# A change to a kernel

A Trainium2 kernel in raw Bass. Each change is traced through the code before it is run; then its result is given, and at the end why.

## The inputs

From the reference program:

~~~python
D_MODEL = 1024
BATCH = 1
SEQ = 1024
DEPTH = 2
A_HEADS = 4
A_QK_DIM = 64
A_V_DIM = 2 * A_QK_DIM
A_QK_COLS = A_HEADS * 2 * A_QK_DIM
A_WIDTH = A_HEADS * A_V_DIM
ROPE_THETA = 500000.0
ROPE_DIM = A_QK_DIM // 4
Q_BLOCK = 128
NEG_INF = -1e30
C_WIDTH = 512
CONV_WIDTH = 3
R_HEADS = 4
R_QK_DIM = 64
R_V_DIM = 2 * R_QK_DIM
R_QK_COLS = R_HEADS * R_QK_DIM
R_WIDTH = R_HEADS * R_V_DIM
R_CHUNK = 128
RET_THETA = 10000.0
N_BRANCH = 3
BRANCH_WIDTH = 512
EPS = 1e-6
SPLIT_SIZES = (A_QK_COLS, A_QK_COLS, A_WIDTH, A_WIDTH,
               C_WIDTH, C_WIDTH, C_WIDTH, C_WIDTH,
               R_QK_COLS, R_QK_COLS, R_WIDTH, R_WIDTH,
               N_BRANCH * D_MODEL)
IN_COLS = sum(SPLIT_SIZES)
D_MIX = D_MODEL
CONV_WIDTH_2 = D_MIX // 4
CONV_GROUPS = 4
CONV_K = 31
MLA_HEADS = 8
MLA_NOPE = 64
MLA_ROPE = 32
MLA_QK = MLA_NOPE + MLA_ROPE
MLA_V = 64
MLA_WIDTH = MLA_HEADS * MLA_V
Q_LORA = 768
KV_LORA = 256
ROPE_THETA_2 = 10000.0
SG_HEADS = 4
SG_CHUNK = 128
def setup_inputs(seed=0):
    out = dict(first_inputs(seed))
    for name, value in second_inputs(seed + 1).items():
        if name != "x":
            out[name + "_2"] = value
    return out
def setup_inputs(seed=0):
    import zlib
    import numpy as np
    out = dict(_drawn_inputs(seed))
    spreads = {}
    factors = {'attn_subln_g': 8.0,
     'final_norm_g': 3.452,
     'conv_b_2': 4.823,
     'conv_ln_g_2': 35.232,
     'conv_ln_b_2': 64.0,
     'conv_pw_b_2': 45.36,
     'q_norm_g_2': 4.593,
     'qk_q_g_2': 5.279,
     'qk_k_g_2': 4.459,
     'sg_ln_g_2': 64.0,
     'sg_ln_b_2': 200.0,
     'sg_b_2': 6.468,
     'branch_norm_g_2': 5.282}
    for name, (base, spread) in spreads.items():
        noise = np.random.default_rng([zlib.crc32(name.encode()), seed]).standard_normal(out[name].shape)
        drawn = base * np.exp(spread * noise) if base else spread * noise
        out[name] = __import__('jax').numpy.asarray(drawn.astype(out[name].dtype))
    for name, factor in factors.items():
        out[name] = (out[name] * factor).astype(out[name].dtype)
    return out
~~~

## The kernel

This version passes the check below. Parts that the changes do not touch are left out, as marked.

~~~python
from contextlib import ExitStack
import numpy as np
import concourse.bass as bass
from concourse import mybir
F32 = mybir.dt.float32
F32R = mybir.dt.float32r
BF16 = mybir.dt.bfloat16
ALU = mybir.AluOpType
ACT = mybir.ActivationFunctionType
AX_X = mybir.AxisListType.X
class Group:
    pass
P = 128
SEQ, D_MODEL, DEPTH = 1024, 1024, 2
KT = D_MODEL // P
NT = SEQ // P
HALF = SEQ // 2
EPS = 1e-6
NEG = -1e30
HEADS = 4
A_QK = 64
B1_TILES = 4
# ... lines 23 to 27 left out
PAD = CONV_K - 1
# ... lines 29 to 57 left out
def panels_of_block1():
    out = []
    for kind, h, half in all_pieces(B1_PRELUDE, B1_SLOTS, HEADS):
# ... lines 61 to 63 left out
    for t in range(B1_TILES):
        out += [(("cx", t), KT, P), (("cc", t), KT, P), (("cb", t), KT, P), (("cz", t), KT, P)]
    out += merge_panels(1)
    for pr in range(HEADS // 2):
        out += [(("rq", pr), KT, P), (("rk", pr), KT, P)]
        for h in (2 * pr, 2 * pr + 1):
            out += [(("rv", h), KT, P), (("rz", h), KT, P)]
    out += merge_panels(2)
# ... lines 72 to 77 stand in the diff
    return out
def panels_of_block2():
    out = []
# ... lines 81 to 88 left out
    for h in range(M_HEADS):
        out += [(("q", h), Q_LORA_T, M_QK), (("kv", h), KV_LORA_T, P)]
# ... lines 91 to 102 left out
def uses_of_block1():
    a = [("s", h, q, c) for h in range(HEADS) for q in range(NT) for c in (0, 1)]
    t = []
    a += [x[0] for x in merge_panels(0)]
# ... lines 107 to 118 stand in the diff
    a = []
    for c in (0, 1):
        a += [("g", c), ("a", c)]
# ... lines 122 to 135 left out
class Ring:
    def __init__(self, name, uses, sem, buffers=2):
        assert len(uses) % buffers == 0, (name, len(uses))
        self.n, self.buffers = len(uses), buffers
        self.at = {u: i for i, u in enumerate(uses)}
        self.filled_sem = sem(f"{name}_filled")
        self.drained_sem = [sem(f"{name}{b}_drained") for b in range(buffers)]
    def buf(self, use):
        return self.at[use] % self.buffers
    def filled(self, L, use, j=0):
        return self.filled_sem, L * self.n + self.at[use] + 1 + 2 * j
    def drained(self, L, use, j=0):
        u = self.at[use]
        return self.drained_sem[u % self.buffers], L * (self.n // self.buffers) + u // self.buffers + 1 + j
    def before(self, use):
        return self.at[use] >= self.buffers
    def room(self, L, use, j=0):
        u = self.at[use]
        return self.drained_sem[u % self.buffers], L * (self.n // self.buffers) + u // self.buffers + j
    def freed(self, use):
        return self.drained_sem[self.at[use] % self.buffers]
class Tally:
    def __init__(self, sem, per_layer, before=0):
        self.sem, self.per, self.before = sem, per_layer, before
    def upto(self, L, k):
        return self.sem, L * self.per + k + self.before
class Chain:
    def __init__(self, sem, per_layer, base=0):
        self.sem, self.per, self.k, self.L, self.base = sem, per_layer, 0, 0, base
    def step(self, eng, ins):
        ins.then_inc(self.sem, 1)
        self.k += 1
        eng.wait_ge(self.sem, self.L * self.per + self.k + self.base)
    def layer(self, L):
        self.k, self.L = 0, L
# ... lines 171 to 197 left out
class K:
# ... lines 199 to 202 left out
    swapr = 512
# ... lines 204 to 210 left out
def build(nc, per1, per2, x, w1, par1, lamv, finalg, w2, par2, pww, sgw, sgb, consts, ropes, out, xs):
    counts = {}
    with ExitStack() as top:
        def sem(name):
            return top.enter_context(nc.semaphore(name))
        def sb(name, shape, dt=F32):
            return top.enter_context(nc.sbuf_tensor(name, shape, dt))
        X = sb("X", [P, KT, SEQ])
        Hhi = sb("Hhi", [P, KT, SEQ], F32R)
        Hlo = sb("Hlo", [P, KT, SEQ], F32R)
# ... lines 221 to 229 left out
        psA = top.enter_context(nc.psum_tensor("psA", [P, 2, SEQ], F32))
        psT = top.enter_context(nc.psum_tensor("psT", [P, 2, SEQ], F32))
# ... lines 232 to 234 left out
        env.ropes, env.out, env.xs, env.X, env.Hhi, env.Hlo = ropes, out, xs, X, Hhi, Hlo
        env.stage, env.Whi, env.Wlo, env.ident, env.ones, env.identb = stage, Whi, Wlo, ident, ones, identb
        env.maskb, env.rope, env.epsc, env.psA, env.psT = maskb, rope, epsc, psA, psT
# ... lines 238 to 240 left out
def halves(ps, m=P, lo=0):
# ... lines 242 to 255 left out
def three_pass(pe, ps, whi, wlo, rhi, rlo, nk, M, begun, first=True, last=True, arrived=None,
               order=None):
# ... lines 258 to 272 left out
def weight_engines(block, s, w_dram, stage, Whi, Wlo, panels, the_runs, load_inputs):
# ... lines 274 to 286 left out
    def _(pool):
# ... lines 288 to 290 left out
        with pool.Fori(0, DEPTH) as L:
            for p0, pairs, sizes, off in the_runs:
                with pool.Fori(0, pairs) as i:
                    for b in (0, 1):
# ... lines 295 to 297 left out
                        pool.tensor_tensor(Whi[:, b, 0:n], stage[:, b, 0:n], s.credit[:, 0:1].broadcast_to([P, n]),
                                           ALU.add).then_inc(s.w_hi, 1)
                        pool.wait_ge(s.w_hi, L * NP + p0 + b + 1 + i * 2)
                        pool.tensor_tensor(Wlo[:, b, 0:n], stage[:, b, 0:n], Whi[:, b, 0:n].bitcast(F32),
                                           ALU.subtract).then_inc(s.w_split, 1)
def first_block(env, per, counts):
    nc, X, Hhi, Hlo, rope, ident, ones = env.nc, env.X, env.Hhi, env.Hlo, env.rope, env.ident, env.ones
    psA, psT, identb, maskb, epsc = env.psA, env.psT, env.identb, env.maskb, env.epsc
    SCALE = A_QK ** -0.5
    with ExitStack() as ctx:
        def sem(name):
            return ctx.enter_context(nc.semaphore("b1_" + name))
        def sb(name, shape, dt=F32):
            return ctx.enter_context(nc.sbuf_tensor("b1_" + name, shape, dt))
        Bhi = sb("Bhi", [P, B1_TILES, SEQ], F32R)
# ... lines 313 to 318 stand in the diff
        lamraw = sb("lamraw", [P, DEPTH, 4 * A_QK])
        lamt = sb("lamt", [P, 2 * A_QK])
        lam = sb("lam", [P, 6])
        gcol = sb("gcol", [P, 1])
        swapa = sb("swapa", [P, P])
        swapr = sb("swapr", [P, P])
# ... lines 325 to 331 left out
        A = Ring("b1A", a_uses, lambda n: ctx.enter_context(nc.semaphore(n)))
        T = Ring("b1T", t_uses, lambda n: ctx.enter_context(nc.semaphore(n)))
        tp, av, f = uses_of_attention(B1_PRELUDE, B1_SLOTS, HEADS)
# ... lines 335 to 354 left out
        rotated = Tally(sem("rotated"), 4 * HEADS)
        nmax = Tally(sem("nmax"), HEADS * NT)
        mixed = Tally(sem("mixed"), HEADS * NT)
        a_sq, a_rs, a_out = (Tally(sem(n), 2 * HEADS) for n in ("a_sq", "a_rs", "a_out"))
        b_hi, b_lo = (Tally(sem(n), 2 * HEADS + 2 * B1_TILES) for n in ("b_hi", "b_lo"))
        merged = Tally(sem("merged"), 2 * KT)
        c_out = Tally(sem("c_out"), B1_TILES)
        rk_scaled, r_rot = Tally(sem("rk_scaled"), HEADS // 2), Tally(sem("r_rot"), HEADS)
        r_sq, r_rs, r_out = (Tally(sem(n), HEADS) for n in ("r_sq", "r_rs", "r_out"))
        m_hi, m_lo = Tally(sem("m_hi"), KT), Tally(sem("m_lo"), KT)
# ... lines 365 to 367 left out
        AQ, AK, AVAL, Z = [wk[:, 0], wk[:, 4]], [wk[:, 1], wk[:, 5]], [wk[:, 2], wk[:, 6]], wk[:, 3]
        RAW = wk[:, 7]
        WT = X[:, 0:4].rearrange("p a b -> p (a b)").rearrange("p (k q) -> p k q", k=NT)
        PR = [[X[:, 4], X[:, 5]], [X[:, 6], X[:, 7]]]
# ... lines 372 to 378 stand in the diff
        ZE = rtab[:, K.zeta - K.dmask:K.decay - K.dmask].rearrange("p (h c) -> p h c", h=2)
        DEC = rtab[:, K.decay - K.dmask:]
        x_tiles = env.x.rearrange("(t p) d -> t p d", p=P)
        xs_v = env.xs.rearrange("j p n -> p j n")
        def by_chunk(ap):
            return ap.rearrange("p (n c) -> p n c", n=NT)
        def every_chunk(ap):
            return ap.unsqueeze(1).broadcast_to([ap.shape[0], NT, ap.shape[1]])
        def tile_of(ap, j):
# ... lines 388 to 393 stand in the diff
                sp.dma_start(dst[:], env.consts[:, k:k + P]).then_inc(consts_in, 16)
            sp.dma_start(wk[:, 0, 0:P], env.consts[:, K.mask:K.mask + P]).then_inc(mask_in, 16)
# ... lines 396 to 406 left out
        def _(pe):
            def panel(L, name, rhi, rlo, nk=KT, j=0, arrived=None):
                p = PAN1[name]
                pe.wait_ge(s.w_split, L * NP + p + 3 + j * 2)
                if name[0] == "out":
                    pe.wait_ge(*x_ready.upto(L + 1, name[1] - 1 + j * 2))
                    dst, done = psA[:, name[1] % 2], out_filled.sem
                else:
                    if A.before(name):
                        pe.wait_ge(*A.room(L, name, j))
                    dst, done = psA[:, A.buf(name)], A.filled_sem
                three_pass(pe, dst, env.Whi[:, p % 2], env.Wlo[:, p % 2], [rhi[:, k] for k in range(nk)],
                           [rlo[:, k] for k in range(nk)], nk, P, s.panel_begun, arrived=arrived).then_inc(done, 1)
# ... lines 420 to 424 left out
            def turn(dst, src, blocks):
                for i in range(blocks):
                    mm = pe.transpose(dst[:, i * P:(i + 1) * P], src[:, i * P:(i + 1) * P], ident[:])
                return mm
            def swap(L, use, raw, mat, raw_tile):
                pe.wait_ge(*A.drained(L, raw))
                if T.before(use):
                    pe.wait_ge(*T.room(L, use))
                full(psT[:, T.buf(use)], mat[:], raw_tile).then_inc(T.filled_sem, 1)
            def scores(L, h, q):
                for c in (0, 1):
# ... lines 436 to 440 left out
                    dst, rows = psA[:, A.buf(use)], slice(c * A_QK, (c + 1) * A_QK)
# ... lines 442 to 448 left out
            def piece(L, use):
# ... lines 450 to 470 left out
                mm.then_inc(F.filled_sem, 1)
            def values(L, h, g):
                pe.wait_ge(*TP.drained(L, (h, 4 * g + 3)))
                pe.wait_ge(*F.drained(L, ("vt", h, 1)))
                if AV.before((h, g)):
                    pe.wait_ge(*AV.room(L, (h, g)))
                for k in range(4 * g + 4):
                    c0 = max(0, k - 4 * g) * P
                    mm = pe.matmul(psAV[:, c0:], AVAL[h % 2][:, k * P:(k + 1) * P], WT[:, k, c0:],
                                   start=k == 0, stop=k == 4 * g + 3)
                mm.then_inc(AV.filled_sem, 1)
            def attention(L):
# ... lines 483 to 485 left out
                for h in range(HEADS):
                    for q in range(NT):
                        if q + 1 < NT:
                            scores(L, h, q + 1)
                        elif h + 1 < HEADS:
                            scores(L, h + 1, 0)
                        for use in pieces(B1_SLOTS, HEADS, h, q, 0):
                            piece(L, use)
                        if q == 4:
                            values(L, h, 0)
                        if q == 0 and h:
                            values(L, h - 1, 1)
                        if TP.before((h, q)):
                            pe.wait_ge(*TP.room(L, (h, q)))
                        pe.wait_ge(*mixed.upto(L, h * NT + q + 1))
                        turn(psTP, PR[q % 2][0], q + 1).then_inc(TP.filled_sem, 1)
                        for use in pieces(B1_SLOTS, HEADS, h, q, 1):
                            piece(L, use)
                values(L, HEADS - 1, 1)
                piece(L, ("ss", HEADS - 1, 1))
# ... lines 506 to 551 stand in the diff
                full(psT[:, T.buf(use)], ones[:], RSQ).then_inc(T.filled_sem, 1)
            pe.wait_ge(consts_in, 64)
            for t in range(NT):
# ... lines 555 to 557 left out
                turn(psA[:, t % 2], wk[:, 2 + t % 2], KT).then_inc(x_turned, 1)
            pe.wait_ge(setup, 1)
            with pe.Fori(0, DEPTH) as L:
                pe.wait_ge(*sq_added.upto(L, KT))
                full(psT[:, 0], ones[:], SQSUM).then_inc(summed.sem, 1)
                attention(L)
                merge(L, 0)
                for c in range(B1_TILES):
# ... lines 566 to 581 stand in the diff
                with pe.Fori(0, KT // 2) as jj:
                    for b in (0, 1):
                        panel(L, ("out", b), Hhi, Hlo, j=jj, arrived=arrived)
            pe.wait_ge(*sq_added.upto(DEPTH, KT))
            full(psT[:, 0], ones[:], SQSUM).then_inc(summed.sem, 1)
        @block.scalar
        def _(act):
            def root(L, use, dst, mean, done, cols=SEQ):
                act.wait_ge(*T.filled(L, use))
                act.activation(dst, psT[:, T.buf(use), 0:cols], ACT.Ln, bias=epsc[:, 0:1], scale=mean)\
                    .then_inc(T.freed(use), 1)
                act.wait_ge(*T.drained(L, use))
                act.activation(dst, dst, ACT.Exp, scale=-0.5).then_inc(done, 1)
            def take(L, use, dst, func=ACT.Copy, j=0):
                act.wait_ge(*A.filled(L, use, j))
                act.activation(dst, psA[:, A.buf(use)], func).then_inc(A.freed(use), 1)
            def exps(L, h, q):
                act.wait_ge(*nmax.upto(L, h * NT + q + 1))
                n = (q + 1) * P
                for c in (0, 1):
                    use = ("s", h, q, c)
                    act.activation(PR[q % 2][c][:, 0:n], psA[:, A.buf(use), 0:n], ACT.Exp,
                                   bias=negmax[:, q % 2, c:c + 1], scale=SCALE,
                                   accum_out=rowsum[:, q % 2, c:c + 1]).then_inc(A.freed(use), 1)
            def piece(L, use):
                kind, h, half = use
                c = slice(half * HALF, (half + 1) * HALF)
                if kind in ("q", "k", "v"):
                    act.wait_ge(*F.filled(L, use))
                    if kind != "q":
                        act.wait_ge(*rotated.upto(L, 4 * h + half + (1 if kind == "k" else 3)))
                    act.activation(RAW[:, c], psF, ACT.Copy).then_inc(F.freed(use), 1)
                elif kind == "z":
                    act.wait_ge(*F.filled(L, use))
                    if h:
                        act.wait_ge(*a_out.upto(L, 2 * h - 1 + half))
                    act.activation(Z[:, c], psF, ACT.Silu).then_inc(F.freed(use), 1)
# ... lines 619 to 628 left out
            def values(L, h, g):
                act.wait_ge(*AV.filled(L, (h, g)))
                if (h, g) != (0, 0):
                    act.wait_ge(*b_lo.upto(L, 2 * h + g))
                act.activation(TMP, psAV, ACT.Square).then_inc(a_sq.sem, 1)
            def attention(L):
# ... lines 635 to 638 left out
                for h in range(HEADS):
                    for q in range(NT):
# ... lines 641 to 652 left out
                        act.wait_ge(*TP.filled(L, (h, q)))
                        act.activation(WT[:, 0:q + 1, (q % 4) * P:(q % 4 + 1) * P],
                                       psTP[:, 0:(q + 1) * P].rearrange("p (k c) -> p k c", c=P),
                                       ACT.Copy).then_inc(TP.freed((h, q)), 1)
# ... lines 657 to 659 left out
                        for use in pieces(B1_SLOTS, HEADS, h, q, 1):
# ... lines 661 to 664 left out
                values(L, HEADS - 1, 1)
                piece(L, ("ss", HEADS - 1, 1))
                split(L, HEADS - 1, 1)
            def gates(L, i):
                with act.Fori(0, KT // 2) as jj:
                    for b in (0, 1):
                        use = ("gate", i, b)
# ... lines 672 to 677 stand in the diff
                    act.wait_ge(sq_added.sem, t - 1)
                act.activation(by_chunk(wk[:, 4 + t % 2]), X[:, :, t * P:(t + 1) * P], ACT.Square)\
                    .then_inc(sq_done.sem, 1)
            with act.Fori(0, DEPTH) as L:
# ... lines 682 to 686 left out
                act_step.step(act, act.activation(wk[:, 2], psT[:, 0], ACT.Ln, bias=epsc[:, 0:1],
                                                  scale=1.0 / D_MODEL))
                act.activation(wk[:, 2], wk[:, 2], ACT.Exp, scale=-0.5).then_inc(rstd.sem, 1)
                for j in range(KT):
                    act.wait_ge(*h_scaled.upto(L, j + 1))
                    act.activation(Hhi[:, j], X[:, j], ACT.Copy).then_inc(h_hi.sem, 1)
# ... lines 693 to 696 left out
                act.wait_ge(*rotated.upto(L, 4 * HEADS))
                act.dma_start(rope[:], env.ropes[1]).then_inc(rope_in.sem, 16)
                gates(L, 0)
                for c in range(B1_TILES):
                    if c:
                        act.wait_ge(*A.drained(L, ("cc", c - 1)))
                    take(L, ("cx", c), wk[:, 4])
                    if c:
                        act.wait_ge(*c_out.upto(L, c))
                    take(L, ("cb", c), wk[:, 5])
                    take(L, ("cz", c), wk[:, 6], ACT.Silu)
                    act.wait_ge(*c_out.upto(L, c + 1))
# ... lines 709 to 738 stand in the diff
                        act.wait_ge(*x_ready.upto(L + 1, jj * 2 + b - 1))
                        act.dma_start(wk[:, 4 + b], tile_of(xs_v, jj * 2 + b)).then_inc(x_back[b].sem, 16)
                        act.wait_ge(*x_ready.upto(L + 1, jj * 2 + b + 1))
                        act.wait_ge(*sq_added.upto(L + 1, jj * 2 + b - 1))
                        act.activation(wk[:, b], tile_of(X, jj * 2 + b), ACT.Square).then_inc(sq_done.sem, 1)
            act.wait_ge(*summed.upto(DEPTH, 1))
            act.activation(wk[:, 2], psT[:, 0], ACT.Ln, bias=epsc[:, 0:1], scale=1.0 / D_MODEL).then_inc(f_sum, 1)
# ... lines 746 to 748 left out
        def _(dve):
            def step(ins):
                dve_step.step(dve, ins)
            def rotate(L, use, raw, raw_tile, dst, done):
                dve.wait_ge(*A.drained(L, raw))
                step(dve.tensor_tensor(dst, raw_tile, rope[:, 0], ALU.mult))
                dve.wait_ge(*T.filled(L, use))
                dve.tensor_tensor(R_ROT, psT[:, T.buf(use)], rope[:, 1], ALU.mult).then_inc(T.freed(use), 1)
                dve.wait_ge(*T.drained(L, use))
                dve.tensor_tensor(dst, dst, R_ROT, ALU.add).then_inc(done, 1)
            def maxima(L, h, q):
                n = (q + 1) * P
                for c in (0, 1):
                    use = ("s", h, q, c)
                    dve.wait_ge(*A.filled(L, use))
# ... lines 764 to 774 left out
            def piece(L, use):
# ... lines 776 to 788 left out
                elif kind == "ss":
                    n = 2 * h + half
                    dve.wait_ge(*a_rs.upto(L, n + 1))
                    dve.scalar_tensor_tensor(out=TMP, in0=psAV, scalar=gcol[:, 0:1], in1=TMP, op0=ALU.mult,
                                             op1=ALU.mult).then_inc(AV.freed((h, half)), 1)
                    dve.wait_ge(*AV.drained(L, (h, half)))
                    dve.wait_ge(*F.drained(L, ("z", h, half)))
                    dve.tensor_tensor(TMP, TMP, Z[:, c], ALU.mult).then_inc(a_out.sem, 1)
            def split(L, h, half):
                c = slice(half * HALF, (half + 1) * HALF)
                dve.wait_ge(*b_hi.upto(L, 2 * h + half + 1))
                dve.tensor_tensor(Blo[:, h, c], TMP, Bhi[:, h, c].bitcast(F32), ALU.subtract)\
                    .then_inc(b_lo.sem, 1)
            def attention(L):
# ... lines 803 to 806 left out
                for h in range(HEADS):
                    for q in range(NT):
# ... lines 809 to 811 left out
                        elif h + 1 < HEADS:
# ... lines 813 to 816 left out
                        for after in (0, 1):
                            for use in pieces(B1_SLOTS, HEADS, h, q, after):
# ... lines 819 to 822 left out
                        for _, head, half in done:
                            split(L, head, half)
                piece(L, ("ss", HEADS - 1, 1))
# ... lines 826 to 833 stand in the diff
                        dve.wait_ge(*A.drained(L, ("gate", i, b), jj * 2))
                        if i == 0:
                            dve.tensor_tensor(tile_of(X, j), wk[:, b], psA[:, A.buf(use)], ALU.mult)\
                                .then_inc(A.freed(use), 1)
                        else:
                            dve.tensor_tensor(wk[:, 2 + b], wk[:, b], psA[:, A.buf(use)], ALU.mult)\
                                .then_inc(A.freed(use), 1)
# ... lines 841 to 875 stand in the diff
                               AX_X).then_inc(sq_added.sem, 1)
            dve.memset(upad[:, 0:2], 0.0).then_inc(dve_step.sem, 1)
            dve.memset(epsc[:], EPS).then_inc(dve_step.sem, 1)
# ... lines 879 to 881 left out
            for t in range(NT):
                dve.wait_ge(x_turned, t + 1)
                dve.tensor_copy(X[:, :, t * P:(t + 1) * P], by_chunk(psA[:, t % 2])).then_inc(x_ready.sem, 1)
# ... lines 885 to 891 left out
            with dve.Fori(0, DEPTH) as L:
# ... lines 893 to 918 left out
                for c in range(B1_TILES):
                    dve.wait_ge(*A.filled(L, ("cc", c)))
                    dve.wait_ge(*A.drained(L, ("cx", c)))
                    dve.tensor_tensor(upad[:, 2:], psA[:, A.buf(("cc", c))], wk[:, 4], ALU.mult)\
                        .then_inc(A.freed(("cc", c)), 1)
                    dve.wait_ge(*A.drained(L, ("cc", c)))
                    for k in range(3):
                        w = cur[:, C1.conv + 4 * k + c:C1.conv + 4 * k + c + 1]
                        if k == 0:
                            step(dve.tensor_scalar(wk[:, 7], upad[:, 0:SEQ], w, None, ALU.mult))
                        else:
                            step(dve.scalar_tensor_tensor(out=wk[:, 7], in0=upad[:, k:k + SEQ], scalar=w,
                                                          in1=wk[:, 7], op0=ALU.mult, op1=ALU.add))
                    dve.wait_ge(*A.drained(L, ("cb", c)))
                    step(dve.tensor_tensor(wk[:, 7], wk[:, 7], wk[:, 5], ALU.mult))
                    dve.wait_ge(*A.drained(L, ("cz", c)))
                    dve.tensor_tensor(wk[:, 7], wk[:, 7], wk[:, 6], ALU.mult).then_inc(c_out.sem, 1)
                    dve.wait_ge(*b_hi.upto(L, 8 + c + 1))
                    dve.tensor_tensor(Blo[:, c], wk[:, 7], Bhi[:, c].bitcast(F32), ALU.subtract)\
# ... lines 938 to 957 stand in the diff
                        dve.wait_ge(*out_filled.upto(L, jj * 2 + b + 1))
                        dve.wait_ge(*x_back[b].upto(L, jj * 16 + 16))
                        dve.tensor_tensor(tile_of(X, jj * 2 + b), psA[:, b], wk[:, 4 + b], ALU.add)\
                            .then_inc(x_ready.sem, 1)
                        dve.wait_ge(*sq_done.upto(L + 1, jj * 2 + b + 1))
                        dve.tensor_tensor(SQSUM, SQSUM, wk[:, b], ALU.add).then_inc(sq_added.sem, 1)
# ... lines 964 to 970 left out
def second_block(env, per, counts):
    nc, X, Hhi, Hlo, rope, ident, ones = env.nc, env.X, env.Hhi, env.Hlo, env.rope, env.ident, env.ones
    psA, psT, identb, maskb, epsc = env.psA, env.psT, env.identb, env.maskb, env.epsc
    SCALE = M_QK ** -0.5
    with ExitStack() as ctx:
        def sem(name):
            return ctx.enter_context(nc.semaphore("b2_" + name))
        def sb(name, shape, dt=F32):
            return ctx.enter_context(nc.sbuf_tensor("b2_" + name, shape, dt))
        wk = sb("wk", [P, 14, SEQ])
# ... lines 981 to 996 left out
        A = Ring("b2A", a_uses, lambda n: ctx.enter_context(nc.semaphore(n)))
        T = Ring("b2T", t_uses, lambda n: ctx.enter_context(nc.semaphore(n)))
# ... lines 999 to 1047 left out
        Q, KK, PR = [wk[:, 4], wk[:, 5]], [wk[:, 6], wk[:, 7]], [wk[:, 8], wk[:, 9]]
        QSQ, ROT, KROT = wk[:, 10], wk[:, 11], wk[:, 9]
        MSQ, MSUM = wk[:, 11], wk[:, 10]
        V = [ypad[:, 0, PAD:PAD + HALF], ypad[:, 0, PAD + HALF:]]
# ... lines 1052 to 1055 left out
        def by_chunk(ap):
            return ap.rearrange("p (n c) -> p n c", n=NT)
        def every_chunk(ap):
            return ap.unsqueeze(1).broadcast_to([ap.shape[0], NT, ap.shape[1]])
# ... lines 1060 to 1063 left out
        def head_rows(h):
            return slice((h % 2) * M_V, (h % 2 + 1) * M_V)
# ... lines 1066 to 1074 left out
        def _(pe):
            def panel(L, name, nk=KT, M=P, j=0, tiles=None, dst=None, done=None, first=True, last=True, arrived=None,
                      order=None):
                p = PAN2[name]
                pe.wait_ge(s.w_split, L * NP + p + 3 + j * 2)
                if dst is None:
                    if A.before(name):
                        pe.wait_ge(*A.room(L, name, j))
                    dst, done = psA[:, A.buf(name)], A.filled_sem
                tiles = tiles or range(nk)
                mm = three_pass(pe, dst, env.Whi[:, p % 2], env.Wlo[:, p % 2], [Hhi[:, k] for k in tiles],
                                [Hlo[:, k] for k in tiles], nk, M, s.panel_begun, first, last,
                                arrived, order)
                if done is not None:
                    mm.then_inc(done, 1)
# ... lines 1090 to 1094 left out
            def turn(dst, src, blocks):
                for i in range(blocks):
                    mm = pe.transpose(dst[:, i * P:(i + 1) * P], src[:, i * P:(i + 1) * P], ident[:])
                return mm
# ... lines 1099 to 1153 left out
            def values(L, h, g):
                rows = head_rows(h)
                pe.wait_ge(*TP.drained(L, (h, 4 * g + 3)))
                pe.wait_ge(*F.drained(L, ("vt", h, 0)))
                if AV.before((h, g)):
                    pe.wait_ge(*AV.room(L, (h, g)))
                for k in range(4 * g + 4):
                    c0 = max(0, k - 4 * g) * P
                    mm = pe.matmul(psAV[rows, c0:], V[h % 2][:, k * M_V:(k + 1) * M_V], WT[:, k, c0:],
                                   start=k == 0, stop=k == 4 * g + 3)
                mm.then_inc(AV.filled_sem, 1)
# ... lines 1165 to 1276 left out
        def _(act):
            def root(L, use, dst, mean, done, rows=slice(0, P)):
                act.wait_ge(*T.filled(L, use))
                act.activation(dst[rows], psT[rows, T.buf(use)], ACT.Ln, bias=epsc[rows, 0:1], scale=mean)\
                    .then_inc(T.freed(use), 1)
                act.wait_ge(*T.drained(L, use))
                act.activation(dst[rows], dst[rows], ACT.Exp, scale=-0.5).then_inc(done, 1)
            def take(L, use, dst, func=ACT.Copy):
                act.wait_ge(*A.filled(L, use))
                act.activation(dst, psA[:, A.buf(use)], func).then_inc(A.freed(use), 1)
# ... lines 1287 to 1448 left out
        def _(dve):
            def step(ins):
                dve_step.step(dve, ins)
# ... lines 1452 to 1506 left out
            def values(L, h, g):
                rows = head_rows(h)
                y = ZM[rows, h // 2, g * HALF:(g + 1) * HALF]
                dve.wait_ge(*AV.filled(L, (h, g)))
                dve.tensor_tensor(y, y, psAV[rows], ALU.mult).then_inc(AV.freed((h, g)), 1)
# ... lines 1512 to 1556 left out
            with dve.Fori(0, DEPTH) as L:
# ... lines 1558 to 1572 left out
                for t in (0, 1):
# ... lines 1574 to 1576 left out
                    for k in range(1, CONV_K):
                        ins = dve.scalar_tensor_tensor(out=YC[:, t], in0=ypad[:, t, k:k + SEQ],
# ... lines 1579 to 1701 left out
def _tables():
# ... lines 1703 to 1720 left out
    for h in range(HEADS):
        t[:, K.dmask + h * P:K.dmask + (h + 1) * P] = np.where(diff >= 0, np.exp(np.maximum(diff, 0) * log_g[h]), 0) * scale
        rows, pr = slice((h % 2) * 64, (h % 2 + 1) * 64), h // 2
# ... lines 1724 to 1767 left out
def kernel(x, norm_g, w_in, attn_lambda, attn_subln_g, conv_w, w_branch, w_out, final_norm_g, norm_g_2,
# ... lines 1769 to 1788 left out
        "sgb": n(sg_b_2),
        "consts": consts,
        "ropes": ropes,
# ... lines 1792 to 1798 stand in the diff
        return nc, build(nc, per1, per2, out=out, xs=xs, **args)
    _, counted = program({}, {})
    nc, _ = program(counted, counted)
    r = run_bass_kernel_spmd(nc, [arrays], core_ids=[0])
    return r.results[0]["out"].reshape(1, SEQ, D_MODEL)
~~~

## The check

Each version is built for the chip and then run in the instruction-level simulator with its race detector on. The run must end, and the outputs must be finite and agree with the reference within bounds. A version can fail by a data race, a semaphore race, a deadlock, NaN or inf, wrong values, a read of memory that it has not written, or a refusal by the build. The simulator fills memory that was never written with NaN and refuses most reads of bytes that still belong to an earlier tile.

## Change 1, to the kernel above

~~~diff
--- before.py
+++ after.py
@@ -72,6 +72,8 @@
     out += [(("out", j), KT, P) for j in range(KT)]
     return out
 def merge_panels(i):
+    if i == 2:
+        return [(("gate", i, j), KT, P) for j in range(KT)] + [(("branch", i, j), B1_TILES, P) for j in range(KT)]
     out = []
     for j in range(KT):
         out += [(("gate", i, j), KT, P), (("branch", i, j), B1_TILES, P)]
@@ -107,12 +109,11 @@
     for c in range(B1_TILES):
         a += [("cx", c), ("cc", c), ("cb", c), ("cz", c)]
     a += [x[0] for x in merge_panels(1)]
-    for pr in range(HEADS // 2):
-        a += [("rq", pr), ("rk", pr)]
-        t += [("swaprq", pr), ("swaprk", pr), ("ks", pr)]
-        for h in (2 * pr, 2 * pr + 1):
-            a += [("rv", h), ("rz", h), ("rs", h), ("ro", h)]
-            t += [("rvt", h), ("kv", h), ("rss", h)]
+    a += [("rq", 0), ("rk", 0), ("rv", 0), ("rz", 0), ("rs", 0), ("rv", 1), ("ro", 0), ("rz", 1), ("rs", 1),
+          ("rq", 1), ("ro", 1), ("rk", 1), ("rv", 2), ("rz", 2), ("rs", 2), ("rv", 3), ("ro", 2), ("rz", 3)]
+    t += [("swaprq", 0), ("swaprk", 0), ("ks", 0), ("rvt", 0), ("kv", 0), ("rvt", 1), ("rss", 0), ("kv", 1),
+          ("swaprq", 1), ("rss", 1), ("swaprk", 1), ("ks", 1), ("rvt", 2), ("kv", 2), ("rvt", 3), ("rss", 2),
+          ("rs", 3), ("kv", 3), ("ro", 3), ("rss", 3)]
     a += [x[0] for x in merge_panels(2)]
     return a, t
 def uses_of_block2():
@@ -313,6 +314,7 @@
         Blo = sb("Blo", [P, B1_TILES, SEQ], F32R)
         wk = sb("wk", [P, 8, SEQ])
         upad = sb("upad", [P, SEQ + 2])
+        rraw = sb("rraw", [P, 2, SEQ])
         par = sb("par", [P, DEPTH, C1.n])
         cur = sb("cur", [P, C1.n])
         fing = sb("fing", [P, KT])
@@ -372,7 +374,7 @@
         TMP, ROT = upad[:, 2:2 + HALF], upad[:, 2 + HALF:]
         SQSUM = wk[:, 7]
         Q, KK, V, R_ROT = wk[:, 0], wk[:, 1], wk[:, 2], wk[:, 7]
-        RSQ, R_RAWQ, R_RAWK, R_RAWV = upad[:, 2:], wk[:, 4], wk[:, 5], wk[:, 6]
+        RSQ, R_RAWQ, R_RAWK, R_RAWV = upad[:, 2:], rraw[:, 0], wk[:, 5], rraw[:, 1]
         KZ, SM, KS, ST, QX = wk[:, 4], wk[:, 4], wk[:, 5], wk[:, 6], wk[:, 7]
         DM = rtab[:, 0:HEADS * P].rearrange("p (h c) -> p h c", h=HEADS)
         XI = rtab[:, K.xi - K.dmask:K.zeta - K.dmask].rearrange("p (h c) -> p h c", h=2)
@@ -388,6 +390,8 @@
             return ap[:, bass.ds(j, 1), :].rearrange("p a b -> p (a b)")
         def head_rows(h):
             return slice((h % 2) * A_QK, (h % 2 + 1) * A_QK)
+        def ring_of(use):
+            return (A, psA) if use in A.at else (T, psT)
         block = ctx.enter_context(nc.Block())
         def load_inputs(sp):
             for k, dst in ((K.ident, ident), (K.ones, ones), (K.swapa, swapa), (K.swapr, swapr)):
@@ -506,46 +510,52 @@
             def merge(L, i):
                 with pe.Fori(0, KT) as j:
                     panel(L, ("gate", i, 0), Hhi, Hlo, j=j)
-                    pe.wait_ge(*b_lo.upto(L, (8, 12, 16)[i]))
-                    pe.wait_ge(*b_hi.upto(L, (8, 12, 16)[i]))
+                    pe.wait_ge(*b_lo.upto(L, (8, 12)[i]))
+                    pe.wait_ge(*b_hi.upto(L, (8, 12)[i]))
                     panel(L, ("branch", i, 0), Bhi, Blo, B1_TILES, j=j)
-            def retain(L, pr, h):
-                rows = head_rows(h)
-                if h % 2 == 0:
-                    use = ("ks", pr)
-                    pe.wait_ge(*rk_scaled.upto(L, pr + 1))
-                    pe.wait_ge(*T.room(L, use))
-                    turn(psT[:, T.buf(use)], KZ, NT).then_inc(T.filled_sem, 1)
+            def turn_keys(L, pr):
+                use = ("ks", pr)
+                pe.wait_ge(*rk_scaled.upto(L, pr + 1))
+                pe.wait_ge(*T.room(L, use))
+                turn(psT[:, T.buf(use)], KZ, NT).then_inc(T.filled_sem, 1)
+            def turn_values(L, h):
                 use = ("rvt", h)
                 pe.wait_ge(*A.drained(L, ("rv", h)))
                 pe.wait_ge(*T.room(L, use))
                 turn(psT[:, T.buf(use)], R_RAWV, NT).then_inc(T.filled_sem, 1)
-                use = ("rs", h)
-                pe.wait_ge(*r_rot.upto(L, 2 * pr + 2))
-                pe.wait_ge(*A.room(L, use))
+            def chunk_scores(L, h):
+                use, rows = ("rs", h), head_rows(h)
+                ring, ps = ring_of(use)
+                pe.wait_ge(*r_rot.upto(L, 2 * (h // 2) + 2))
+                pe.wait_ge(*ring.room(L, use))
                 for n in range(NT):
                     c = slice(n * P, (n + 1) * P)
-                    mm = pe.matmul(psA[:, A.buf(use), c], KK[rows, c], Q[rows, c], start=True, stop=True)
-                mm.then_inc(A.filled_sem, 1)
-                use = ("kv", h)
+                    mm = pe.matmul(ps[:, ring.buf(use), c], KK[rows, c], Q[rows, c], start=True, stop=True)
+                mm.then_inc(ring.filled_sem, 1)
+            def chunk_states(L, h):
+                use, rows = ("kv", h), head_rows(h)
                 pe.wait_ge(*T.drained(L, ("rvt", h)))
-                pe.wait_ge(*T.drained(L, ("ks", pr)))
+                if h % 2 == 0:
+                    pe.wait_ge(*T.drained(L, ("ks", h // 2)))
                 pe.wait_ge(*T.room(L, use))
                 for n in range(NT - 1):
                     mm = pe.matmul(psT[rows, T.buf(use), n * P:(n + 1) * P],
                                    KS[:, n * P + (h % 2) * A_QK:n * P + (h % 2 + 1) * A_QK],
                                    V[:, n * P:(n + 1) * P], start=True, stop=True)
                 mm.then_inc(T.filled_sem, 1)
-                use = ("ro", h)
-                pe.wait_ge(*A.room(L, use))
-                pe.wait_ge(*A.drained(L, ("rs", h)))
+            def chunk_outputs(L, h):
+                use, rows = ("ro", h), head_rows(h)
+                ring, ps = ring_of(use)
+                pe.wait_ge(*ring.room(L, use))
+                pe.wait_ge(*ring_of(("rs", h))[0].drained(L, ("rs", h)))
                 pe.wait_ge(*T.drained(L, ("kv", h)))
                 for n in range(NT):
                     c = slice(n * P, (n + 1) * P)
-                    mm = pe.matmul(psA[:, A.buf(use), c], V[:, c], SM[:, c], start=True, stop=n == 0)
+                    mm = pe.matmul(ps[:, ring.buf(use), c], V[:, c], SM[:, c], start=True, stop=n == 0)
                     if n:
-                        mm = pe.matmul(psA[:, A.buf(use), c], ST[rows, c], QX[rows, c], start=False, stop=True)
-                mm.then_inc(A.filled_sem, 1)
+                        mm = pe.matmul(ps[:, ring.buf(use), c], ST[rows, c], QX[rows, c], start=False, stop=True)
+                mm.then_inc(ring.filled_sem, 1)
+            def head_squares(L, h):
                 use = ("rss", h)
                 pe.wait_ge(*r_sq.upto(L, h + 1))
                 pe.wait_ge(*T.room(L, use))
@@ -566,16 +576,52 @@
                     for n in ("cx", "cc", "cb", "cz"):
                         panel(L, (n, c), Hhi, Hlo)
                 merge(L, 1)
-                for pr in range(HEADS // 2):
-                    panel(L, ("rq", pr), Hhi, Hlo)
-                    panel(L, ("rk", pr), Hhi, Hlo)
-                    swap(L, ("swaprq", pr), ("rq", pr), swapr, R_RAWQ)
-                    swap(L, ("swaprk", pr), ("rk", pr), swapr, R_RAWK)
-                    for h in (2 * pr, 2 * pr + 1):
-                        panel(L, ("rv", h), Hhi, Hlo)
-                        panel(L, ("rz", h), Hhi, Hlo)
-                        retain(L, pr, h)
-                merge(L, 2)
+                panel(L, ("rq", 0), Hhi, Hlo)
+                panel(L, ("rk", 0), Hhi, Hlo)
+                panel(L, ("rv", 0), Hhi, Hlo)
+                swap(L, ("swaprq", 0), ("rq", 0), swapr, R_RAWQ)
+                swap(L, ("swaprk", 0), ("rk", 0), swapr, R_RAWK)
+                panel(L, ("rz", 0), Hhi, Hlo)
+                turn_keys(L, 0)
+                turn_values(L, 0)
+                chunk_scores(L, 0)
+                chunk_states(L, 0)
+                panel(L, ("rv", 1), Hhi, Hlo)
+                chunk_outputs(L, 0)
+                turn_values(L, 1)
+                head_squares(L, 0)
+                panel(L, ("rz", 1), Hhi, Hlo)
+                chunk_scores(L, 1)
+                chunk_states(L, 1)
+                panel(L, ("rq", 1), Hhi, Hlo)
+                chunk_outputs(L, 1)
+                swap(L, ("swaprq", 1), ("rq", 1), swapr, R_RAWQ)
+                head_squares(L, 1)
+                panel(L, ("rk", 1), Hhi, Hlo)
+                panel(L, ("rv", 2), Hhi, Hlo)
+                swap(L, ("swaprk", 1), ("rk", 1), swapr, R_RAWK)
+                panel(L, ("rz", 2), Hhi, Hlo)
+                turn_keys(L, 1)
+                turn_values(L, 2)
+                chunk_scores(L, 2)
+                chunk_states(L, 2)
+                panel(L, ("rv", 3), Hhi, Hlo)
+                chunk_outputs(L, 2)
+                turn_values(L, 3)
+                head_squares(L, 2)
+                panel(L, ("rz", 3), Hhi, Hlo)
+                chunk_scores(L, 3)
+                chunk_states(L, 3)
+                panel(L, ("gate", 2, 0), Hhi, Hlo)
+                chunk_outputs(L, 3)
+                panel(L, ("gate", 2, 1), Hhi, Hlo)
+                head_squares(L, 3)
+                for j in range(2, KT):
+                    panel(L, ("gate", 2, j), Hhi, Hlo)
+                pe.wait_ge(*b_lo.upto(L, 16))
+                pe.wait_ge(*b_hi.upto(L, 16))
+                for j in range(KT):
+                    panel(L, ("branch", 2, j), Bhi, Blo, B1_TILES)
                 def arrived(k):
                     pe.wait_ge(*m_hi.upto(L, k + 1))
                     pe.wait_ge(*m_lo.upto(L, k + 1))
@@ -672,6 +718,19 @@
                         act.wait_ge(*A.drained(L, ("branch", i, 0), jj * 2 + b - 2))
                         act.wait_ge(*A.filled(L, use, jj * 2))
                         act.activation(wk[:, b], psA[:, A.buf(use)], ACT.Sigmoid).then_inc(A.freed(use), 1)
+            def keys(L, pr):
+                act.wait_ge(*T.filled(L, ("ks", pr)))
+                act.activation(KS, psT[:, T.buf(("ks", pr))], ACT.Copy).then_inc(T.freed(("ks", pr)), 1)
+            def head_norm(L, h):
+                use = ("ro", h)
+                ring, ps = ring_of(use)
+                act.wait_ge(*ring.filled(L, use))
+                if h:
+                    act.wait_ge(*b_lo.upto(L, 12 + h))
+                act.activation(RSQ, ps[:, ring.buf(use)], ACT.Square).then_inc(r_sq.sem, 1)
+                root(L, ("rss", h), RSQ, 1.0 / P, r_rs.sem)
+                act.wait_ge(*r_out.upto(L, h + 1))
+                act.activation(Bhi[:, h], RSQ, ACT.Copy).then_inc(b_hi.sem, 1)
             for t in range(NT):
                 act.wait_ge(x_ready.sem, t + 1)
                 if t >= 2:
@@ -709,30 +768,29 @@
                     act.activation(Bhi[:, c], wk[:, 7], ACT.Copy).then_inc(b_hi.sem, 1)
                 gates(L, 1)
                 act.wait_ge(*merged.upto(L, KT))
-                for pr in range(HEADS // 2):
-                    take(L, ("rq", pr), R_RAWQ)
-                    take(L, ("rk", pr), R_RAWK)
-                    for h in (2 * pr, 2 * pr + 1):
-                        take(L, ("rv", h), R_RAWV)
-                        if h:
-                            act.wait_ge(*r_out.upto(L, h))
-                        take(L, ("rz", h), Z, ACT.Silu)
-                        if h % 2 == 0:
-                            act.wait_ge(*T.filled(L, ("ks", pr)))
-                            act.activation(KS, psT[:, T.buf(("ks", pr))], ACT.Copy).then_inc(T.freed(("ks", pr)), 1)
-                        use = ("ro", h)
-                        act.wait_ge(*A.filled(L, use))
-                        if h:
-                            act.wait_ge(*b_lo.upto(L, 12 + h))
-                        act.activation(RSQ, psA[:, A.buf(use)], ACT.Square).then_inc(r_sq.sem, 1)
-                        root(L, ("rss", h), RSQ, 1.0 / P, r_rs.sem)
-                        act.wait_ge(*r_out.upto(L, h + 1))
-                        act.activation(Bhi[:, h], RSQ, ACT.Copy).then_inc(b_hi.sem, 1)
-                gates(L, 2)
+                take(L, ("rq", 0), R_RAWQ)
+                take(L, ("rk", 0), R_RAWK)
+                take(L, ("rv", 0), R_RAWV)
+                take(L, ("rz", 0), Z, ACT.Silu)
+                keys(L, 0)
+                take(L, ("rv", 1), R_RAWV)
+                head_norm(L, 0)
+                take(L, ("rz", 1), Z, ACT.Silu)
+                take(L, ("rq", 1), R_RAWQ)
+                head_norm(L, 1)
+                take(L, ("rk", 1), R_RAWK)
+                take(L, ("rv", 2), R_RAWV)
+                take(L, ("rz", 2), Z, ACT.Silu)
+                keys(L, 1)
+                take(L, ("rv", 3), R_RAWV)
+                head_norm(L, 2)
+                take(L, ("rz", 3), Z, ACT.Silu)
+                take(L, ("gate", 2, 0), wk[:, 0], ACT.Sigmoid)
+                head_norm(L, 3)
+                for j in range(1, KT):
+                    take(L, ("gate", 2, j), wk[:, j], ACT.Sigmoid)
                 for j in range(KT):
                     act.wait_ge(*merged.upto(L, KT + j + 1))
-                    if j == 0:
-                        act.wait_ge(*A.filled(L, ("gate", 2, 0), KT - 1))
                     act.activation(Hhi[:, j], X[:, j], ACT.Copy).then_inc(m_hi.sem, 1)
                 with act.Fori(0, KT // 2) as jj:
                     for b in (0, 1):
@@ -826,8 +884,6 @@
                 split(L, HEADS - 1, 1)
             def merge(L, i):
                 with dve.Fori(0, KT // 2) as jj:
-                    if i == 2:
-                        dve.wait_ge(*merged.upto(L, KT))
                     for b in (0, 1):
                         use, j = ("branch", i, b), jj * 2 + b
                         dve.wait_ge(*A.filled(L, use, jj * 2))
@@ -841,35 +897,60 @@
                             dve.wait_ge(*A.drained(L, use, jj * 2))
                             dve.tensor_tensor(tile_of(X, j), tile_of(X, j), wk[:, 2 + b], ALU.add)\
                                 .then_inc(merged.sem, 1)
-            def retain(L, pr, h):
-                rows = head_rows(h)
+            def last_merge(L):
+                dve.wait_ge(*merged.upto(L, KT))
+                for j in range(KT + 1):
+                    if j < KT:
+                        use = ("branch", 2, j)
+                        dve.wait_ge(*A.filled(L, use))
+                        dve.wait_ge(*A.drained(L, ("gate", 2, j)))
+                        dve.tensor_tensor(wk[:, j], wk[:, j], psA[:, A.buf(use)], ALU.mult)\
+                            .then_inc(A.freed(use), 1)
+                        dve.wait_ge(*A.drained(L, use))
+                        dve.tensor_tensor(X[:, j], X[:, j], wk[:, j], ALU.add).then_inc(merged.sem, 1)
+                    if j:
+                        dve.wait_ge(*m_hi.upto(L, j))
+                        dve.tensor_tensor(Hlo[:, j - 1], X[:, j - 1], Hhi[:, j - 1].bitcast(F32), ALU.subtract)\
+                            .then_inc(m_lo.sem, 1)
+            def values(L, h):
                 use = ("rvt", h)
                 dve.wait_ge(*T.filled(L, use))
                 dve.tensor_copy(V, psT[:, T.buf(use)]).then_inc(T.freed(use), 1)
+            def masked(L, h):
                 use = ("rs", h)
-                dve.wait_ge(*A.filled(L, use))
-                dve.tensor_tensor(by_chunk(SM), by_chunk(psA[:, A.buf(use)]), every_chunk(DM[:, h]), ALU.mult)\
-                    .then_inc(A.freed(use), 1)
+                ring, ps = ring_of(use)
+                dve.wait_ge(*ring.filled(L, use))
+                dve.tensor_tensor(by_chunk(SM), by_chunk(ps[:, ring.buf(use)]), every_chunk(DM[:, h]), ALU.mult)\
+                    .then_inc(ring.freed(use), 1)
+            def states(L, h):
+                rows = head_rows(h)
                 use = ("kv", h)
                 kv = psT[:, T.buf(use)]
                 dve.wait_ge(*T.filled(L, use))
                 step(dve.tensor_copy(ST[rows, P:2 * P], kv[rows, 0:P]))
                 for n in range(1, NT - 1):
                     ins = dve.scalar_tensor_tensor(out=ST[rows, (n + 1) * P:(n + 2) * P],
-                                                   in0=ST[rows, n * P:(n + 1) * P], scalar=DEC[rows, pr:pr + 1],
+                                                   in0=ST[rows, n * P:(n + 1) * P], scalar=DEC[rows, h // 2:h // 2 + 1],
                                                    in1=kv[rows, n * P:(n + 1) * P], op0=ALU.mult, op1=ALU.add)
                     if n < NT - 2:
                         step(ins)
                     else:
                         ins.then_inc(T.freed(use), 1)
+            def head_tail(L, h):
                 use = ("ro", h)
+                ring, ps = ring_of(use)
                 dve.wait_ge(*r_rs.upto(L, h + 1))
-                dve.tensor_tensor(RSQ, psA[:, A.buf(use)], RSQ, ALU.mult).then_inc(A.freed(use), 1)
-                dve.wait_ge(*A.drained(L, use))
+                dve.tensor_tensor(RSQ, ps[:, ring.buf(use)], RSQ, ALU.mult).then_inc(ring.freed(use), 1)
+                dve.wait_ge(*ring.drained(L, use))
                 dve.wait_ge(*A.drained(L, ("rz", h)))
                 dve.tensor_tensor(RSQ, RSQ, Z, ALU.mult).then_inc(r_out.sem, 1)
                 dve.wait_ge(*b_hi.upto(L, 12 + h + 1))
                 dve.tensor_tensor(Blo[:, h], RSQ, Bhi[:, h].bitcast(F32), ALU.subtract).then_inc(b_lo.sem, 1)
+            def decayed(L, pr):
+                dve.wait_ge(*r_rot.upto(L, 2 * pr + 2))
+                dve.tensor_tensor(by_chunk(KZ), by_chunk(KK), every_chunk(ZE[:, pr]), ALU.mult)\
+                    .then_inc(rk_scaled.sem, 1)
+                step(dve.tensor_tensor(by_chunk(QX), by_chunk(Q), every_chunk(XI[:, pr]), ALU.mult))
             def add_squares(t):
                 dve.wait_ge(sq_done.sem, t + 1)
                 dve.reduce_sum(SQSUM[:, t * P:(t + 1) * P], wk[:, 4 + t % 2].rearrange("p (k c) -> p c k", k=KT),
@@ -938,20 +1019,29 @@
                         .then_inc(b_lo.sem, 1)
                 merge(L, 1)
                 dve.wait_ge(*rope_in.upto(L, 32))
-                for pr in range(HEADS // 2):
-                    rotate(L, ("swaprq", pr), ("rq", pr), R_RAWQ, Q, r_rot.sem)
-                    rotate(L, ("swaprk", pr), ("rk", pr), R_RAWK, KK, r_rot.sem)
-                    dve.wait_ge(*r_rot.upto(L, 2 * pr + 2))
-                    step(dve.tensor_tensor(by_chunk(QX), by_chunk(Q), every_chunk(XI[:, pr]), ALU.mult))
-                    dve.tensor_tensor(by_chunk(KZ), by_chunk(KK), every_chunk(ZE[:, pr]), ALU.mult)\
-                        .then_inc(rk_scaled.sem, 1)
-                    for h in (2 * pr, 2 * pr + 1):
-                        retain(L, pr, h)
-                merge(L, 2)
-                for j in range(KT):
-                    dve.wait_ge(*m_hi.upto(L, j + 1))
-                    dve.tensor_tensor(Hlo[:, j], X[:, j], Hhi[:, j].bitcast(F32), ALU.subtract)\
-                        .then_inc(m_lo.sem, 1)
+                rotate(L, ("swaprq", 0), ("rq", 0), R_RAWQ, Q, r_rot.sem)
+                rotate(L, ("swaprk", 0), ("rk", 0), R_RAWK, KK, r_rot.sem)
+                decayed(L, 0)
+                values(L, 0)
+                masked(L, 0)
+                states(L, 0)
+                values(L, 1)
+                head_tail(L, 0)
+                masked(L, 1)
+                states(L, 1)
+                rotate(L, ("swaprq", 1), ("rq", 1), R_RAWQ, Q, r_rot.sem)
+                head_tail(L, 1)
+                rotate(L, ("swaprk", 1), ("rk", 1), R_RAWK, KK, r_rot.sem)
+                decayed(L, 1)
+                values(L, 2)
+                masked(L, 2)
+                states(L, 2)
+                values(L, 3)
+                head_tail(L, 2)
+                masked(L, 3)
+                states(L, 3)
+                head_tail(L, 3)
+                last_merge(L)
                 dve.memset(SQSUM, 0.0)
                 with dve.Fori(0, KT // 2) as jj:
                     for b in (0, 1):
@@ -1792,7 +1882,7 @@
     }
     arrays = {f"in_{k}": np.ascontiguousarray(v) for k, v in arrays.items()}
     def program(per1, per2):
-        nc = bacc.Bacc("TRN2", target_bir_lowering=False, num_devices=1)
+        nc = bacc.Bacc("TRN2", target_bir_lowering=False, num_devices=1, dynamic_dma_scratch_size=4096)
         args = {k[3:]: nc.dram_tensor(k, v.shape, F32, kind="ExternalInput").ap() for k, v in arrays.items()}
         out = nc.dram_tensor("out", (SEQ, D_MODEL), F32, kind="ExternalOutput").ap()
         xs = nc.dram_tensor("xs", (KT, P, SEQ), F32, kind="Internal").ap()
~~~

### Trace

1. Hunks in order.
- `merge_panels(2)` lists 8 gates, then 8 branches.
- Ring A gets an 18-entry retention list and ring T a 20-entry one. `rs`/`ro` of head 3 move to T.
- `rraw` [P,2,SEQ] is added, and `R_RAWQ`/`R_RAWV` move into it.
- `ring_of` picks the ring of a use.
- PE: `retain` is split into functions and reordered; gates and branches are unrolled.
- ACT: `keys`, `head_norm`, gates into `wk[:, j]`, and the `KT - 1` gate wait removed.
- DVE: `last_merge`, split retention, `decayed`, and the `m_lo` loop folded into `last_merge`.
- The DMA scratch is set to 4096.

2. Ring lengths. A had 2*(2+8)=20 retention uses and now has 18. T had 2*(3+6)=18 and now has 20. Both stay even, so `len(uses) % buffers == 0` holds. Before retention A has 64+16+16+16=112 uses, so `("rq",0)` sits on buffer 0.

3. Does PE fill in list order, since `filled` counts position? The A calls run rq0 rk0 rv0 rz0 rs0 rv1 ro0 rz1 rs1 rq1 ro1 rk1 rv2 rz2 rs2 rv3 ro2 rz3 gate0 gate1..7 branch0..7, which is the list. The T calls run swaprq0 swaprk0 ks0 rvt0 kv0 rvt1 rss0 kv1 swaprq1 rss1 swaprk1 ks1 rvt2 kv2 rvt3 rss2 rs3 kv3 ro3 rss3, equal too. The weight panels keep rq rk rv rz rv rz per pair, then gates and branches, in PE's order.

4. Space: `rraw` costs 8192 bytes per partition. The swizzle of the total cannot be formed from printed lines. The Trainium skill's SBUF page subtracts a 16 KiB descriptor scratch; at 4096 bytes that frees 12288, more than the 8192 added. Whether a Pool DMA needs the larger scratch is in unprinted lines.

5. First pair. `take` rv0 goes to rraw1; rv1 overwrites it only after `A.filled` rv1, which PE issues after `turn_values(L, 0)`. The PSUM page says matmuls start and complete in program order, so that closes. `KS` shares wk5 with `R_RAWK`: `keys` waits for ks0, which waits `rk_scaled`, after the K rotation read wk5. `SM` over `KZ`: `masked` waits for rs0, which follows the key transposes.

6. Is QX ready, now that `rk_scaled` comes before it? `decayed` ends with `step(...QX...)`, so DVE waits there; `chunk_outputs` waits for kv0's drain, issued by a later DVE instruction. Ordered.

7. Middle, heads 1 and 2. `R_ROT` is wk7, as is `QX`. The second Q rotation writes it after `T.filled` swaprq1, and PE issues that swap after `chunk_outputs(L, 1)`, the last reader of the old QX. `KZ` of pair 1 over `SM` follows the same swap. `values(L, 2)` overwrites V after rvt2, again behind that output. Z for rz2 is behind `r_out.upto(L, 2)` in `head_norm(L, 1)`.

8. The dropped ks wait for odd heads: PE already waited for that drain at the even head, and the semaphore never falls. It is redundant.

9. Head 3 on T. rs3 is index 16 (buffer 0, after rvt3), kv3 17 (after rss2), ro3 18 (after rs3), rss3 19 (after kv3). Each room is released before it is needed. The ro3 groups run start then accumulate chunk by chunk, so no two groups are open at once. ACT's Square of ro3 is ordered before DVE's freeing read through `r_rs`.

10. Could this cycle? ACT takes gate0, then waits for ro3, which PE issues after gate0. Root needs rss3, after gate1; gate1's room wait needs only rz3's drain, already taken. r_sq 4 needs b_lo 15, from `head_tail(L, 2)`. The chain advances.

11. Gates into all of wk. wk0 = Q: rs3 precedes gate0 on PE. wk1 to wk7 follow `head_norm(L, 3)`, whose `r_out` wait lies behind the Z read and all of ro3. wk7 is later reset by `memset(SQSUM, 0.0)`, after the last add on DVE.

12. The removed wait for the last gate before writing Hhi: `merged` KT+1 needs branch0, which PE issues after every gate panel. Hhi and Hlo are therefore no longer being read by gates.

13. Next, what did the separate `m_lo` loop protect? Before, `merge(L, 2)` finished all branch reads, and only then did DVE raise `m_lo`. So `pe.wait_ge(*m_lo.upto(L, k + 1))` with k=0 implied that psA was empty. Now `last_merge` raises `m_lo` number 1 at j=1, right after reading branch1.

14. Branch buffers: gate0 is A index 112+18=130, branch0 is 138, so branch6 is 144 (buffer 0) and branch7 is 145 (buffer 1). PE may fill branch6 once branch4 is drained, and branch7 once branch5 is drained. Then it reaches `panel(L, ("out", b), ...)` with b=0.

15. That path takes `dst, done = psA[:, name[1] % 2]`, buffer 0, without `A.room`. Its waits are w_split, `x_ready.upto(L + 1, -1)` and `arrived`. At L=0 the x_ready value is 8-1=7, given the startup increments of one per tile (8), and this is already met. The constructor's `before` is unprinted, but ACT's use of `upto(L + 1, n + 1)` for the first new tile fits 0.

16. `arrived(0)` needs m_hi 1 and m_lo 1, both raised by iteration j=1. DVE reads branch6 from psA buffer 0 at iteration j=6: `wk[:, j], psA[:, A.buf(use)]`. So out0's first matmul may write buffer 0 with no edge from branch6's read. Does branch7's room help? It waits for branch5's drain, at j=5, before the read in question. Nothing else on PE waits for branch6's drain.

17. The body of `three_pass` is left out. `arrived` takes a tile index and waits for that tile only, which makes sense as one call ahead of each k. Only all eight waits ahead of the first matmul would cover branch6 (m_lo 6 follows its read). Branch7's roughly 24 matmuls may let DVE get there first in time, but that is not an order. The PSUM page also reports a matmul racing a VectorE read of one bank as a collision.

18. Out1 on buffer 1 is safe: out0 in front of it has passed `arrived(7)`, and m_lo 8 follows branch7's read.

19. Weighing: rings, aliases and waits in retention hold, and no cycle was found. The fault met first is PE's write of out0 into psA buffer 0 against DVE's unread branch6, the ordering lost when `m_lo` was interleaved with the merge. The forecast is a data race in PSUM; the remaining doubt is the unprinted `three_pass`.

Verdict before the run: it fails with a data race (chance of passing: 22 in 100).

### Result

The version failed with a data race.

~~~text
PsumBankConflict: PSUM bank conflict (core 0): PE WRITE(psA) and the earlier DVE READ(psA) both use PSUM bank 0, partitions 0-31, and nothing orders them: the earlier instruction is DVE instruction #448 and engine PE is only synchronized with DVE instructions through #445.
Prior Instruction I-8144 : DVE TensorTensor wait:S[b1A0_drained]>=R[DVE_tmp_8141] out=[dt.float32@b1_wk_set+6144:[[8192, 128], [1, 1024]]] in=[dt.float32@b1_wk_set+6144:[[8192, 128], [1, 1024]], dt.float32@psA_set:[[2048, 128], [1, 1024]]] op=AluOpType.mult  update:S[b1A0_drained]++1
Current Instruction I-5126 :  PE Matmult wait:S[b1_m_lo]>=R[PE_tmp_723] out=[dt.float32@psA_set:[[2048, 128], [1, 512]]] in=[dt.float32r@Hhi_set:[[8192, 128], [1, 512]], dt.float32r@Whi_set:[[2048, 128], [1, 128]]] start_tensor_calc=True stop_tensor_calc=False tile_size=(128, 128) tile_position=(0, 0)  update:S[b1_panel_begun]++1
~~~

## Trying a fix

Step 16 found this fault. `b1_wk_set+6144` is `wk[:, 6]`, so DVE instruction #448 is the read of `("branch", 2, 6)` in `last_merge`; PE's matmul out0 writes the same PSUM bank 0, waiting only on `b1_m_lo`, which covers #445. The repair is an edge from branch6's drain to out0.

~~~diff
--- before.py
+++ after.py
@@ -623,4 +623,5 @@
                 for j in range(KT):
                     panel(L, ("branch", 2, j), Bhi, Blo, B1_TILES)
+                pe.wait_ge(*A.drained(L, ("branch", 2, KT - 2)))
                 def arrived(k):
                     pe.wait_ge(*m_hi.upto(L, k + 1))
~~~

Branch6 is use 144 of 146, so the wait asks for `L * 73 + 73` on `b1A0_drained`, the last count of that buffer in the layer. DVE reaches it without needing an out panel, so no cycle arises. Out1 is behind `arrived(7)`, whose `m_lo` follows branch7's read. No space or count changes. The remaining risk is a second fault hidden behind the first, in unprinted lines or in the reduced DMA scratch. Chance of passing: 85 in 100.

The patched version passed the check.

The pass confirms the order from branch 6's read to out0; the patched version was not run on a chip. The patch cures the fault, giving up only a start of out0 before that read has ended; a separate `m_lo` loop would also cure it but give up more. "waiting only on `b1_m_lo`, which covers #445" is false: PE also waits on other semaphores, and #445 comes from branch 7's room wait. That `arrived(7)` shields out1 rests on the left-out `three_pass`.

## Why change 1 failed

The rule comes from the message: a PE write and an earlier DVE read of one PSUM bank need an order. Formerly `merge(L, 2)` ended before the separate `m_lo` loop, so the first `m_lo` implied all branch reads done.

On a chip (not run) the order is missing too: out0 could overwrite unread data, and the PSUM page says an overlapping access raises `PSUM_COLLISION` and spoils reads. Whether timing makes them meet is unmeasured.

The trace in hindsight. The trace's forecast was right. Steps 13 to 16 decided it: the early `m_lo`, the out panel without a room wait, and the recount placing branch 6 on buffer 0.

Step 17 is false in "Only all eight waits ahead of the first matmul would cover branch6": `m_lo` 6 is raised after branch 6's read, so the first six suffice.

Step 17's use of `arrived` and its 24 matmuls rest on the left-out `three_pass`; the message shows the first out matmul waiting on `m_lo`. Step 18 also leans on that body. Step 15's `x_ready` value rests on an unprinted Tally.

The patched version's pass settles, in the simulator, the doubts of step 4 (space, scratch) and the ring and alias closures.

To carry over. When a semaphore raised after a loop is moved into it, list what its first increment used to imply besides its named data. Here check each PSUM buffer that is refilled without a room wait.
